# A change to a kernel

A Trainium2 kernel in raw Bass. Each change is traced through the code before it is run; then its result is given, and at the end why.

## The inputs

From the reference program:

~~~python
D_MODEL = 1024
BATCH = 1
SEQ = 512
DEPTH = 2
N_A = DEPTH // 2
N_B = DEPTH - N_A
N_VRES = max(N_A - 1, 0)
HEAD_DIM = 64
N_HEADS = D_MODEL // HEAD_DIM
D_FF = 4 * D_MODEL
DECAY_LORA = 64
AAA_LORA = 64
MV_LORA = 32
GATE_LORA = 160
Q_BLOCK = 128
N_MOD = 6
NORM_EPS = 1e-6
GN_EPS = 64e-5
L2_EPS = 1e-12
CTX_LEN = 256
GRID_W = 64
N_MIXERS = 2
EXPAND = 2
D_INNER = EXPAND * D_MODEL
MLSTM_HEADS = 4
MLSTM_HEAD_DIM = D_INNER // MLSTM_HEADS
CHUNK = 64
CONV_K = 3
FOURIER_GROUPS = 8
FOURIER_GROUP_DIM = D_INNER // FOURIER_GROUPS
N_MLSTM_LAYERS = (DEPTH + 1) // 2
N_FOURIER_LAYERS = DEPTH // 2
LAST_MLSTM = ((DEPTH - 1) // N_MIXERS) * N_MIXERS
EPS = 1e-6
H = MLSTM_HEADS
DH = MLSTM_HEAD_DIM
_drawn_inputs = setup_inputs
def setup_inputs(seed=0):
    out = dict(first_inputs(seed))
    for name, value in second_inputs(seed + 1).items():
        if name != "x":
            out[name + "_2"] = value
    return out
def setup_inputs(seed=0):
    import zlib
    import numpy as np
    out = dict(_drawn_inputs(seed))
    spreads = {}
    factors = {'rw_w1': 8.0,
     'rw_w2': 8.0,
     'rw_kk': 3.925,
     'rw_ka': 3.745,
     'rw_lnw': 4.175,
     'rw_lnb': 6.234,
     'kv_norm_g': 8.0,
     'kv_mod_b': 8.0,
     'kv_kg': 8.0,
     'fx_qg': 8.0,
     'm_conv_b_2': 2.97,
     'm_b_i_2': 8.0}
    for name, (base, spread) in spreads.items():
        noise = np.random.default_rng([zlib.crc32(name.encode()), seed]).standard_normal(out[name].shape)
        drawn = base * np.exp(spread * noise) if base else spread * noise
        out[name] = __import__('jax').numpy.asarray(drawn.astype(out[name].dtype))
    for name, factor in factors.items():
        out[name] = (out[name] * factor).astype(out[name].dtype)
    return out
~~~

## The kernel

This version passes the check below. Parts that the changes do not touch are left out, as marked.

~~~python
from contextlib import ExitStack
import numpy as np
import concourse.bass as bass
from concourse import mybir
F32 = mybir.dt.float32
F32R = mybir.dt.float32r
ACT = mybir.ActivationFunctionType
ALU = mybir.AluOpType
AX = mybir.AxisListType
ds = bass.ds
P = 128
T = 512
D = 1024
KT = D // P
# ... lines 15 to 19 left out
CH = 64
# ... lines 21 to 28 left out
NORM_EPS, GN_EPS = 1e-6, 64e-5
# ... lines 30 to 32 left out
def blocks(w, width=256, kt=8):
# ... lines 34 to 37 left out
    out = np.zeros((b.shape[0], P, BLK), w.dtype)
    out[:, :, :kt * width] = b
    return out
def padded(w, rows, n):
    out = np.zeros((rows, n), np.asarray(w).dtype)
    out[:w.shape[0], :w.shape[1]] = w
    return out
def stream(x):
# ... lines 46 to 50 left out
    lora_w, lora_a = np.zeros((1, P, BLK), np.float32), np.zeros((1, P, BLK), np.float32)
    lora_w[0, :64, :D] = x["rw_w2"][0]
    lora_a[0, 64:, :D] = x["rw_a2"][0]
    a1 = np.zeros((D, P), np.float32)
# ... lines 55 to 75 left out
    made = [("made", f"qk{h}", np.zeros((1, P, BLK), np.float32)) for h in range(4)]
# ... lines 77 to 85 left out
def head_weights(x):
    wif = np.asarray(x["m_w_if_2"][0])
    gate = np.zeros((4, P, 12, GW), wif.dtype)
# ... lines 89 to 101 left out
def vectors(x):
# ... lines 103 to 120 left out
    bias = np.zeros((P, 1), np.float32)
    for d in range(2):
        bias[64 * d:64 * d + 4, 0] = x["m_b_i_2"][0, d]
        bias[64 * d + 32:64 * d + 36, 0] = x["m_b_f_2"][0, d]
    v["bif"] = bias
# ... lines 126 to 128 left out
def constants():
    c = {}
    i = np.arange(P)
# ... lines 132 to 137 stand in the diff
    c["eye"] = i[:, None] % CH == t[None]
    c["centre"] = np.eye(P) - same / 64
    c["keep"] = np.tile(np.arange(T) % CH != 0, (P, 1))
# ... lines 141 to 145 left out
    c["lows"] = np.where(i[:, None] % 32 < 16, 0.0, -1.0)
    gate_row = 64 * (t[None, :16] // 8) + 32 * (t[None, :16] // 4 % 2) + t[None, :16] % 4
    c["gates"] = np.zeros((P, P))
# ... lines 149 to 156 stand in the diff
    return {k: np.asarray(v, np.float32) for k, v in c.items()}
def folded_channels():
    order = [np.concatenate([np.arange(P), [P], np.arange(2 * P - 1, P, -1)]) + 2 * P * g for g in range(ET // 2)]
# ... lines 160 to 172 left out
def layout(x):
    seq = stream(x)
    vec, con = vectors(x), constants()
    ch, tok = dft_tables()
    query, key, qk_gates, value_gates = head_weights(x)
    arrays = {
        "wst": np.concatenate([b for kind, _, b in seq if kind == "split"]),
        "wqt": query, "wkt": key, "gqk": qk_gates, "gv": value_gates,
        "vec": np.concatenate(list(vec.values()), 1),
        "con": np.concatenate(list(con.values()), 1),
        "xT": np.ascontiguousarray(np.asarray(x["x"])[0].T.reshape(KT, P, T).transpose(1, 0, 2)),
# ... lines 184 to 191 left out
    vat, cat = {}, {}
    for table, parts in ((vat, vec), (cat, con)):
        at = 0
# ... lines 195 to 197 left out
    return arrays, plan, vat, cat
# ... lines 199 to 204 left out
class Engine:
# ... lines 206 to 212 left out
    def up16(self, sem):
        self.made[sem] = self.made.get(sem, 0) + 16
        self.latest = sem
        return sem, 16
# ... lines 217 to 220 left out
    def last(self):
        return self.latest, self.book.base.get(self.latest, 0) + self.made[self.latest]
    def need(self, sem, k=1):
# ... lines 224 to 236 left out
        def at(start, step, i):
            return {s: start.get(s, 0) + (i * step[s] if step[s] else 0) for s in step}
# ... lines 239 to 243 left out
class Signal:
    def __init__(self, label, handle):
        self.label, self.handle, self.base, self.made = label, handle, 0, 0
    def inc(self):
        self.made += 1
        return self.handle, 1
    def dma(self):
        self.made += 16
        return self.handle, 16
    def at(self, n):
        return self.handle, self.base + n
# ... lines 255 to 259 left out
    def sem(self, name):
        if name not in self.sems:
            self.sems[name] = self.ctx.enter_context(self.nc.semaphore(name))
        return self.sems[name]
# ... lines 264 to 284 left out
def program(nc, A, out, plan, vat, cat):
    ctx = ExitStack()
    with ctx:
        book = Book(nc, ctx)
        PE, AC, VE, GP, SP = book.engines
        sem = book.sem
        signal = book.flag
        def fixed(name, shape, dt=F32):
# ... lines 293 to 299 left out
        vec = fixed("vec_sb", [P, A["vec"].shape[1]])
        con = fixed("con_sb", [P, A["con"].shape[1]])
        started = fixed("started", [P, len(LAGGED)])
        mod = [fixed(f"mod{i}", [P, 48]) for i in range(2)]
# ... lines 304 to 306 left out
        coef = fixed("coef", [P, 8, KT])
# ... lines 308 to 316 left out
        def tiles(name, at, n=None, dt=F32, shape=None):
            shape = shape or [P, n, T]
            words = int(np.prod(shape[1:]))
            assert at * T + words <= NT * T, (name, at, words, NT)
            if name not in named:
                named[name] = nc.alloc_sbuf_tensor_at(name, shape, dt, offset=off0 + at * 2048)
            return named[name]
        ps = ctx.enter_context(nc.psum_tensor("ps", [P, 8, 512], F32))
        def V(name, i=None, n=1):
            at, width = vat[name]
            return vec[:, at:at + width] if i is None else vec[:, at + i:at + i + n]
        def C(name):
            at, width = cat[name]
            return con[:, at:at + width]
        ident, ones, head = C("ident"), C("ones"), C("head")
        raws = [kind for kind, _, n in plan for _ in range(n)]
        source, firsts, at = [], {}, {"split": 0, "made": 0}
# ... lines 334 to 347 left out
        def load_weights(sp, upto):
            upto = min(upto, len(raws))
            while sent["dma"] < upto:
                r = sent["dma"]
                if r < RAW:
                    sp.dma_start(wraw[:, r], A["wst"][r]).then_inc(w_full[r], 16)
                    sent["dma"] += 1
                    continue
                if raws[r] == "made":
                    sp.wait_ge(qk_stored, 64 * (source[r] + 1))
                    sp.wait_ge(w_split, r - RAW + 1)
                    sp.dma_start(wraw[:, r % RAW], d_qk[source[r]]).then_inc(w_full[r % RAW], 16)
                    sent["dma"] += 1
                    continue
                n = 1
                while r + n < upto and raws[r + n] == "split":
                    n += 1
                turns, c0, w0 = n // 2, r - RAW + 1, source[r]
                def one(k, i):
                    sp.wait_ge(w_split, c0 + k + 2 * i)
                    sp.dma_start(wraw[:, (r + k) % RAW], A["wst"][ds(w0 + k + 2 * i, 1)].rearrange(
                        "a p c -> (a p) c")).then_inc(w_full[(r + k) % RAW], 16)
                if turns > 1:
                    with sp.Fori(0, turns) as i:
                        one(0, i)
                        one(1, i)
                    rest = range(2 * turns, n)
                else:
                    rest = range(n)
                for k in rest:
                    one(k, 0)
                sent["dma"] += n
# ... lines 380 to 382 left out
        def in_quarters(pool, q, s, f, quarter_high, quarter_split):
            for n in range(4):
                c = slice(n * BLK // 4, (n + 1) * BLK // 4)
                made, count = (quarter_high, n + 1) if n < 3 else (sem("w_high"), q + 1)
                pool.tensor_tensor(whi[:, s, c], wraw[:, f, c], C("zero").broadcast_to([P, BLK // 4]), ALU.add).then_inc(made, 1)
# ... lines 388 to 411 left out
                        o = pool.tensor_tensor(whi[:, s, c], wraw[:, f, c], C("zero").broadcast_to([P, width]), ALU.add)
# ... lines 413 to 535 left out
        sq = tiles("sq", 28, 4)
        stat = fixed("stat", [P, 2, 4])
        def square(e, k, src, squared, summed, ring=None):
            if k >= 4:
                e.wait_ge(*summed.at(k - 3))
            e.activation((sq if ring is None else ring)[:, k % 4], src, ACT.Square).then_inc(*squared.inc())
        def square_sum(e, k, squared, summed, ring=None, to=7, n=4):
            e.wait_ge(*squared.at(k + 1))
            for t in range(n):
                o = e.matmul(ps[:, to, t:t + 1], (sq if ring is None else ring)[:, k % 4, P * t:P * t + P], ones[:, 0:1],
                             start=k == 0 and t == 0, stop=k == KT - 1, skip_group_check=True)
            o.then_inc(*summed.inc())
        def root(e, rooted, at=7):
            e.activation(stat[:, 0], ps[:, at, :4], ACT.Sqrt, bias=C("epsn"), scale=1.0 / D).then_inc(*rooted.inc())
        def inverse_root(e, rooted, inverted):
            e.wait_ge(*rooted.at(1))
            e.reciprocal(stat[:, 1], stat[:, 0]).then_inc(*inverted.inc())
        def spread_root(e, inverted, spread):
            e.wait_ge(*inverted.at(1))
            for t in range(4):
                o = e.matmul(ps[:, 7, P * t:P * t + P], stat[:, 1, t:t + 1].broadcast_to([P, P]), ident,
                             start=True, stop=True)
            o.then_inc(*spread.inc())
        def norm_of_x(gain, shift, fresh=True):
            rooted, inverted, spread = signal("rooted"), signal("inverted"), signal("root_spread")
            scaled, rounded, parted = signal("x_scaled"), signal("x_rounded"), signal("x_parted")
            def on_pe(e):
                if fresh:
                    spread_root(e, inverted, spread)
            def on_act(e, beside=None):
                if fresh:
                    root(e, rooted)
                if beside is not None:
                    beside()
                for k in range(KT):
                    e.wait_ge(*scaled.at(k + 1))
                    e.activation(hh[:, k], ps[:, 4 + k % 3], ACT.Identity, bias=shift(k)).then_inc(*rounded.inc())
            def on_dve(e):
                if fresh:
                    inverse_root(e, rooted, inverted)
                    e.wait_ge(*spread.at(1))
                for k in range(KT + 1):
                    if k < KT:
                        if k >= 3:
                            e.wait_ge(*parted.at(k - 2))
                        e.scalar_tensor_tensor(ps[:, 4 + k % 3], x_sb[:, k], gain(k), ps[:, 7], ALU.mult,
                                               ALU.mult).then_inc(*scaled.inc())
                    if k:
                        e.wait_ge(*rounded.at(k))
                        e.scalar_tensor_tensor(hl[:, k - 1], ps[:, 4 + (k - 1) % 3], shift(k - 1),
                                               hh[:, k - 1].bitcast(F32), ALU.add, ALU.subtract).then_inc(*parted.inc())
            return on_pe, on_act, on_dve, lambda k: [parted.at(k + 1)]
        def gains(e, j, g, scale):
            e.scalar_tensor_tensor(coef[:, j], scale, 1.0, g, ALU.add, ALU.mult).then_inc(*VE.up(sem("dve")))
# ... lines 590 to 593 left out
        def load_query(e, u):
            e.dma_start(query_w[:, u % 2].rearrange("p k c -> p (k c)"), A["wqt"][u]).then_inc(query_in[u % 2], 16)
        def load_key(e, h):
            e.dma_start(key_w.rearrange("p k t -> p (k t)"), A["wkt"][h]).then_inc(key_in, 16)
            e.dma_start(qk_gate_w[:].rearrange("p a k c -> p (a k c)"), A["gqk"][h]).then_inc(qk_gate_in, 16)
# ... lines 599 to 621 left out
        def fold_turn(pe, u, bank_):
            return pe.matmul(ps[:, bank_, P:P + GW], fold_rows[:], C("stack"), start=True, stop=True)
        def qk_read_out(act, u, bank_):
            h, m = u // 4, u % 4
            if m == 0:
                act.wait_ge(qk_gate_in, 16 * (h + 1))
                act.activation(qk_gate_w[:, 1], qk_gate_w[:, 1], ACT.Copy, scale=KS).then_inc(gate_scaled, 1)
# ... lines 629 to 654 left out
                act.wait_ge(fold_read, u + 2)
                act.dma_start(d_fold[h], fold_out[:].rearrange("p m c -> p (m c)")).then_inc(fold_stored, 16)
        x_sb = tiles("x", 0, KT)
# ... lines 658 to 700 stand in the diff
                chain = sem("dve")
                dve.memset(hpad[:, :, 0:1], 0.0).then_inc(*VE.up(chain))
                dve.wait_ge(*row_ready.at(1))
                for n in range(8):
                    dve.wait_ge(*first_in[n].at(16))
# ... lines 706 to 715 stand in the diff
        hid, hidh, hidl = tiles("hid", 0, 1), tiles("hidh", 2, 1, F32R), tiles("hidl", 3, 1, F32R)
        hidg, ksq = tiles("hidg", 0, 2), tiles("ksq", 0, 2)
        sgh, sgl = tiles("sgh", 4, 2, F32R), tiles("sgl", 6, 2, F32R)
# ... lines 719 to 725 left out
                      for n, at in (("a", 17), ("b", 33), ("c", 57)))
        rwkv_inputs = ("wr", "w1a1", "g1", "w2", "wk", "a2", "wv")
        MIX_ORDER = (0, 1, 4, 5, 2, 3)
# ... lines 729 to 735 stand in the diff
            kk_squared, kk_summed = signal("kk_squared"), signal("kk_summed")
            kk_rooted, kk_inverted, kk_spread = signal("kk_rooted"), signal("kk_inverted"), signal("kk_spread")
            gain_made, keys_made, scanned = signal("gain_made"), signal("keys_made"), signal("scanned")
            decays, decayed, step = signal("decays_made"), signal("tile_decayed"), signal("own_step")
            small = signal("small_tables")
# ... lines 741 to 743 left out
            def kkw(k):
                return V("pair", 5 * k)
# ... lines 746 to 751 left out
            def _(sp):
                load_key(sp, 0)
# ... lines 754 to 759 stand in the diff
            @block.tensor
            def _(pe):
                def full(name, n, width, j, after=lambda i: None):
                    buf, first = mix_to[j], KT * MIX_ORDER.index(j)
                    for i in range(n):
                        if i == 0 and width == 256:
                            block_by_tile(pe, firsts[name][1], buf[0], buf[1], lambda k: [mix_ready.at(first + k + 1)])
                        else:
                            block_of(pe, firsts[name][1] + i, 0, buf[0], buf[1], KT, width,
                                     tile_ready=(lambda k: mix_ready.at(first + k + 1)) if i == 0 else None)
                        after(i)
# ... lines 771 to 776 stand in the diff
                        pe.matmul(ps[b:b + GW, 7], C("slide")[:, c:c + GW], ksq[:, k % 2], start=k < 4,
                                  stop=k >= 4).then_inc(*kk_summed.inc())
                def spread(g):
# ... lines 780 to 785 left out
                full("wr", 4, 256, 0)
# ... lines 787 to 790 left out
                full("g1", 1, 256, 5)
# ... lines 792 to 797 left out
                full("wk", 4, 256, 2, lambda i: kk_sums(2 * i - 2, 2 * i - 1) if i else None)
# ... lines 799 to 801 left out
                for n in range(KT):
# ... lines 803 to 805 left out
                    if n == 0:
                        spread(0)
                    if n + 1 < KT:
# ... lines 809 to 817 stand in the diff
                    if n >= 2:
                        dve.wait_ge(*mix_ready.at(n - 1))
                    dve.scalar_tensor_tensor(ps[:, 5 + n % 2], hpad[:, k, :T], V(f"mu{j}", k), ps[:, 3 + n % 2],
# ... lines 821 to 841 left out
                def scan(g):
                    dve.wait_ge(*read_done(12 + g))
                    dve.tensor_tensor_scan(cum[:, g], C("keep"), cum[:, g], 0.0, ALU.mult, ALU.add).then_inc(*scanned.inc())
                def inverse_lengths():
# ... lines 846 to 852 left out
                    dve.scalar_tensor_tensor(kk_rows[:], kk_rows[:].bitcast(F32), C("lows"), kk_len[:], ALU.mult,
                                             ALU.add).then_inc(*kk_inverted.inc())
                def decay(g):
# ... lines 856 to 862 left out
                    else:
                        dve.wait_ge(*small.at(4))
# ... lines 865 to 874 left out
                    stepped(dve.tensor_tensor(chunked(rx), chunked(rx), at, ALU.mult))
                    dve.wait_ge(*step.at(n))
# ... lines 877 to 892 stand in the diff
                dve.tensor_scalar(one_ka, V("pair")[:, 1::5], -1.0, 1.0, ALU.mult, ALU.add).then_inc(*small.inc())
                mixing_all(1, 0)
# ... lines 895 to 897 left out
                    rr = slice(64 * n, 64 * n + 64)
                    hidden_low(n, hid[rr, 0], hidl[rr, 0], hidh[rr, 0])
# ... lines 900 to 905 stand in the diff
                for b in range(2):
                    dve.memset(ep[:, b, :, 0:1], 1.0).then_inc(*small.inc())
                inverse_lengths()
                for g in range(KT):
                    decay(g)
            @block.scalar
# ... lines 912 to 923 stand in the diff
                def round_mix():
                    n = highs[0]
# ... lines 926 to 928 left out
                def high(n):
                    for _ in range(n):
                        if parts_made[0] < len(mixes):
                            keep()
                        round_mix()
                def read_out(dst, func, bias=0.0, rows=slice(0, P)):
                    b = bank()
                    act.wait_ge(*AC.need(acc_ready))
                    act.activation(dst, ps[rows, b], func, bias=bias).then_inc(*AC.up(acc_free[b]))
                def hidden(x, func, hi, rows=slice(0, P)):
                    read_out(x, func, rows=rows)
                    act.wait_ge(*AC.last())
# ... lines 941 to 944 left out
                def pair_of(g):
                    if g >= 2:
                        act.wait_ge(*kk_spread.at(g - 1))
                    two = C("bands")[:, 2 * g:2 * g + 2].rearrange("p (h c) -> p h c", c=1).broadcast_to([P, 2, CH])
                    act.activation(kk_pairs[:, g % 2].rearrange("p (h c) -> p h c", h=2), two, ACT.Copy).then_inc(*kk_paired.inc())
                def decays_of(g):
                    if g:
                        act.wait_ge(*keys_made.at(g))
                    act.activation(ps[:, 4], a_sb[:, g], ACT.Identity, bias=one_ka[:, g:g + 1],
                                   scale=V("pair", 5 * g + 1)).then_inc(*gain_made.inc())
                    if g == 0:
                        act.wait_ge(*small.at(2))
                    act.wait_ge(*scanned.at(g + 1))
                    if g >= 2:
                        act.wait_ge(*decayed.at(2 * (g - 1)))
                    c = cum[:, g].rearrange("p (c t) -> p c t", t=CH)
# ... lines 961 to 976 stand in the diff
                high(4)
                hidden_half(0, ACT.Tanh)
                high(4)
                hidden_half(1, ACT.Copy)
                act.wait_ge(*hid_ready.at(2))
                for n in range(2):
                    high(3)
                    hidden(hidg[:, n], ACT.Sigmoid, sgh[:, n])
                high(2)
                def root_lengths():
                    act.wait_ge(*kk_summed.at(KT))
                    act.activation(kk_len[:], ps[:, 7], ACT.Sqrt).then_inc(*kk_rooted.inc())
                for g in range(KT):
                    read_out(cum[:, g], ACT.Sigmoid, V("w0", g))
                    if g == 3:
# ... lines 992 to 997 stand in the diff
                    read_out(k_sb[:, k], ACT.Copy)
                    act.wait_ge(*AC.last())
                    if k >= 2:
                        act.wait_ge(*kk_summed.at(k - 1))
                    act.activation(ksq[:, k % 2], k_sb[:, k], ACT.Square, scale=kkw(k)).then_inc(*kk_squared.inc())
                for g in range(KT):
                    read_out(a_sb[:, g], ACT.Sigmoid, V("a0", g))
                    if g == 2:
                        root_lengths()
                act.wait_ge(*AC.last())
                decays_of(0)
                decays_of(1)
                for g in range(KT):
                    act.wait_ge(*decays.at(2 * g + 2))
                    read_out(v_sb[:, g], ACT.Copy)
                    if g + 2 < KT:
                        pair_of(g + 2)
# ... lines 1015 to 1048 left out
        def s_units(*pairs):
            return [(("SP", p), "v") for p in pairs]
# ... lines 1051 to 1072 left out
        before = {name: order[i - 7][0] for i, (name, _) in enumerate(order) if i >= 7}
        for p in (5, 6, 7):
            before["SP", p] = "SP", p - 3
            unit_bank["SP", p] = unit_bank["SP", p - 3]
        def linear(e, name, xhi, xlo, part=(0, None), nk=8, width=256, **kw):
# ... lines 1078 to 1084 left out
            def two(f, i):
                for j in range(2):
                    block_of(f, q + j, 2 * i, xhi, xlo, nk, width, **kw)
            PE.loop(e, (hi - lo) // 2, two)
        def one_of(buf, i):
            return buf[:, ds(i, 1)].rearrange("p a t -> p (a t)")
        def add_to_x(e, gate, n=KT):
            def four(f, i):
                for j in range(4):
                    b = bank()
                    f.wait_ge(*VE.need(acc_ready))
                    xt = one_of(x_sb, 4 * i + j)
# ... lines 1097 to 1099 left out
        def add_to_x_once(e, gate, squared, added, spare):
            for m in range(KT):
                b = bank()
                e.wait_ge(*VE.need(acc_ready))
                e.scalar_tensor_tensor(x_sb[:, m], ps[:, b], gate(m), x_sb[:, m], ALU.mult,
# ... lines 1105 to 1113 left out
        def squares_of_x(e, squared, added, spare, beside=None):
            for k in range(KT):
# ... lines 1116 to 1122 left out
                e.activation(square_at(k, spare), x_sb[:, k], ACT.Square).then_inc(*squared.inc())
        def add_square(e, k, squared, added, spare):
            if not 0 < k < KT - 1:
                return
            e.wait_ge(*squared.at(k + 1))
# ... lines 1128 to 1135 left out
        def summed_blocks(e, block, squared, added, summed, beside=None):
# ... lines 1137 to 1142 left out
            e.wait_ge(*squared.at(KT))
            sum_of(e, sq_last, 0, False, True).then_inc(*summed.inc())
        yg = tiles("yg", 24, 2)
        phase_start()
        with nc.Block() as block:
# ... lines 1148 to 1152 left out
            inverted, inv_out, inv_in = signal("blocks_inverted"), signal("inverse_out"), signal("inverse_in")
# ... lines 1154 to 1159 left out
            squared, added, summed = signal("x_squared"), signal("square_added"), signal("square_summed")
            row_in, row_ready = signal("cond_row_in"), signal("cond_row_ready")
# ... lines 1162 to 1164 left out
            def load_cond(e, n):
                if n >= 8:
                    e.wait_ge(*cond_used.at(n - 7))
                e.dma_start(cond_w[n % 8][:].rearrange("p m k -> p (m k)"),
                            A["wcond"][MOD0 + 8 + n]).then_inc(*cond_in[n % 8].dma())
            def project_sync(sp):
# ... lines 1171 to 1175 left out
                sp.wait_ge(*by_dve.at(nth["SP", 3][1]))
                sp.dma_start(row[:], A["crow"][0]).then_inc(*row_in.dma())
                sp.wait_ge(*by_dve.at(nth["SP", 7][1]))
# ... lines 1179 to 1183 left out
            def gate_tile(pe, n):
                pe.wait_ge(*by_dve.at(nth["SP" if n < 2 else "Y", n if n < 2 else 4 + n][1]))
                block_of(pe, firsts["g2"][1], 0, sgh, sgl, 2, D, m0=n, mn=1, tell=n == 0)
            def project_tensor(pe):
                block_of(pe, firsts["g2"][1], 0, sgh, sgl, 2, D, m0=4, mn=4, tell=False)
                pe.wait_ge(*by_dve.at(nth["SP", 7][1]))
# ... lines 1190 to 1201 left out
            def project_scalar(act):
                for k in range(KT):
                    act.wait_ge(*AC.need(acc_free[k % NACC]))
                    act.activation(hh[:, k], yg[:, k % 2], ACT.Copy).then_inc(*AC.up(sem("rounded")))
                    if k == 5:
                        act.wait_ge(*row_in.at(16))
                        act.wait_ge(*by_dve.at(nth["SP", 7][1]))
                        act.activation(row_at, row[:], ACT.Silu).then_inc(*row_ready.inc())
                qk_read_out(act, 7, 6)
                act.dma_start(x_sb[:], A["xT"]).then_inc(*AC.up16(sem("x_again")))
# ... lines 1212 to 1216 left out
            def project_vector(dve, finish):
                chain = sem("dve")
                def cond_block(n):
                    if n == 0:
                        dve.wait_ge(*row_ready.at(1))
# ... lines 1222 to 1227 left out
                for k in range(KT + 1):
                    if k < KT:
# ... lines 1230 to 1233 left out
                        dve.wait_ge(*by_dve.at(nth["SP", k][1]))
# ... lines 1235 to 1245 left out
                dve.scalar_tensor_tensor(gate, gate, 1.0, V("modb0", 16, 8), ALU.add, ALU.add).then_inc(*VE.up(chain))
                dve.wait_ge(*VE.last())
                dve.wait_ge(*VE.need(sem("x_again"), 16))
                for m in range(KT):
# ... lines 1250 to 1257 left out
                    if m == 4:
                        dve.wait_ge(*cond_used.at(12))
                        dve.tensor_tensor(mod[0][:, 24:40], mod[0][:, 24:40], V("modb0", 24, 16), ALU.add).then_inc(*VE.up(chain))
                        dve.wait_ge(*VE.last())
# ... lines 1262 to 1265 left out
            def _(sp):
                def bonus_out(d):
                    sp.wait_ge(*by_dve.at(nth["BS", 2 * d + 1][1]))
                    sp.dma_start(d_vb[:, 2 * d:2 * d + 2], arena[:, 65 + 2 * d:67 + 2 * d]).then_inc(*vb_out[d].dma())
                def blocks_out(hf):
                    sp.wait_ge(*by_dve.at(nth["GB", 4 * hf + 3, 1][1]))
                    src = arena[:, A_t(4 * hf):A_t(4 * hf) + 4].rearrange("p a (i t) -> p (a i) t", t=CH)
                    for q in range(4):
                        dst = d_blk[hf, 32 * q:32 * q + 32].rearrange("i (s t) -> s i t", t=32)
                        sp.dma_start(dst, src[32 * q:32 * q + 32, :, 32 * (q % 2):32 * (q % 2) + 32]).then_inc(*blk_out.dma())
                def blocks_in(hf):
                    sp.wait_ge(*blk_out.at(64 * (hf + 1)))
                    sp.dma_start(tt.rearrange("p s t -> p (s t)"), d_blk[hf]).then_inc(*blk_in.dma())
                def inverse_back(hf):
                    sp.wait_ge(*inverted.at(hf + 1))
                    sp.dma_start(d_inv[hf], tt.rearrange("p s t -> p (s t)")).then_inc(*inv_out.dma())
                    sp.dma_start(d_turn[hf], tn.rearrange("p s t -> p (s t)")).then_inc(*inv_out.dma())
# ... lines 1283 to 1286 left out
                    for q in range(4):
                        src = d_inv[hf, 32 * q:32 * q + 32].rearrange("i (s t) -> s i t", t=32)
                        sp.dma_start(dst[32 * q:32 * q + 32, :, 32 * (q % 2):32 * (q % 2) + 32], src).then_inc(*inv_in.dma())
                    for q in (0, 2):
                        src = d_turn[hf, 32 * q:32 * q + 32].rearrange("i (s t) -> s i t", t=32)
                        sp.dma_start(t11[hf][32 * q:32 * q + 32].rearrange("p (i t) -> p i t", t=32),
                                     src).then_inc(*inv_in.dma())
# ... lines 1294 to 1305 left out
                sp.dma_start(arena[:, 25:33], d_vb).then_inc(*vb_in.dma())
# ... lines 1307 to 1311 left out
            def _(pool):
# ... lines 1313 to 1315 left out
                for hf in HALVES:
# ... lines 1317 to 1325 left out
                    pool.tensor_copy(tn, tt.rearrange("p s t -> p t s")).then_inc(*inverted.inc())
# ... lines 1327 to 1559 left out
            def _(act):
# ... lines 1561 to 1607 left out
                def y_squares(hf):
                    for p in range(4 * hf, 4 * hf + 4):
# ... lines 1610 to 1612 left out
                        act.activation(ysq[:, p % 2], arena[:, YV_t(p)], ACT.Square).then_inc(*y_squared.inc())
                    act.wait_ge(*y_summed.at(4 * hf + 4))
                    act.activation(ylen, ps[:, 7, P * hf:P * hf + P], ACT.Sqrt, bias=C("epsg"),
                                   scale=1.0 / 64).then_inc(*y_rooted.inc())
                def y_pairs():
                    act.wait_ge(*vb_out[3].at(16))
                    for p in range(KT):
                        two = C("heads")[:, 2 * p:2 * p + 2].rearrange("p (h c) -> p h c", c=1).broadcast_to([P, 2, CH])
                        act.activation(ypairs[:, p].rearrange("p (h c) -> p h c", h=2), two, ACT.Copy).then_inc(*y_paired.inc())
# ... lines 1622 to 1730 left out
                        taken(dve.scalar_tensor_tensor(r_sb[:, p], ps[:, unit_bank["SP", p]], V("pair", 5 * p + 4),
                                                       arena[:, 25 + p], ALU.add, ALU.add))
# ... lines 1733 to 1775 left out
        def mlp_phase(layer, gain_no, context=False):
# ... lines 1777 to 1779 left out
            with nc.Block() as block:
                norm_pe, norm_act, norm_dve, normed = norm_of_x(lambda k: coef[:, gain_no, k:k + 1],
                                                                lambda k: mod[layer][:, 24 + k:25 + k])
                squared, added, summed = signal("x_squared"), signal("square_added"), signal("square_summed")
# ... lines 1784 to 1788 left out
                row_in, row_ready = signal("cond_row_in"), signal("cond_row_ready")
# ... lines 1790 to 1793 left out
                def load_cond(act, n):
                    if n >= 2:
                        act.wait_ge(*cond_used.at(n - 1))
                    act.dma_start(cond_w[n % 2][:].rearrange("p m k -> p (m k)"),
                                  A["wcond"][cond_from[layer][n]]).then_inc(*cond_in[n % 2].dma())
# ... lines 1799 to 2085 left out
        with nc.Block() as block:
# ... lines 2087 to 2091 left out
            squared, summed = [signal("q_squared"), signal("k_squared")], [signal("q_summed"), signal("k_summed")]
            rooted, inverted, root_high = signal("qk_rooted"), signal("qk_inverted"), signal("root_high")
# ... lines 2094 to 2096 left out
            inverse, spread = signal("sum_inverse"), signal("sum_spread")
            x_squared, x_added, x_summed = signal("x_squared"), signal("square_added"), signal("square_summed")
# ... lines 2099 to 2114 left out
            def _(pe):
# ... lines 2116 to 2127 left out
                def scale(i, j):
                    if i >= 2:
                        pe.wait_ge(*(gated if j else weighted).at(i - 1))
                    elif i:
                        pe.wait_ge(*pair_normed.at(j + 1))
                    pe.matmul(ps[:, VALUES if j else SPREAD], pair_rows[:, i], rms_split[:, j], start=True,
                              stop=True).then_inc(*gain_spread.inc())
# ... lines 2135 to 2215 left out
            def _(act):
# ... lines 2217 to 2226 left out
                def root_of(j):
                    act.wait_ge(*summed[j].at(2))
                    act.activation(lengths[j][:], ps[:, 5 + j], ACT.Sqrt, bias=C("epsn"),
                                   scale=1.0 / 64).then_inc(*rooted.inc())
# ... lines 2231 to 2406 left out
        with nc.Block() as block:
# ... lines 2408 to 2415 left out
            rooted, inverted = signal("rooted"), signal("inverted")
# ... lines 2417 to 2419 left out
            scaled, rounded, parted = signal("h_scaled"), signal("h_rounded"), signal("h_parted")
# ... lines 2421 to 2463 left out
            def _(pe):
# ... lines 2465 to 2490 left out
                def passes(to, j, m, k, part, begins):
                    wh, wl = (w[:, (first + j) % SPL].rearrange("p (k c) -> p k c", k=KT)[:, k, P * m:P * m + P] for w in (whi, wlo))
                    for n, (w, x) in enumerate(((wh, h2h), (wh, h2l), (wl, h2h))):
                        o = pe.matmul(to, w, x[:, k, part], start=begins and n == 0, stop=k == KT - 1 and n == 2,
                                      skip_group_check=True)
# ... lines 2496 to 2573 left out
            def _(act):
# ... lines 2575 to 2595 left out
                def value_read(h, n):
# ... lines 2597 to 2601 left out
                    act.activation(vsb[:, n], ps[:, b], ACT.Identity, bias=vsum[:, n:n + 1],
                                   scale=512.0).then_inc(*AC.up(acc_taken))
# ... lines 2604 to 2607 left out
                def round_h(n):
                    src, gain, norm, shift, k, part, width = h_of(n)
# ... lines 2610 to 2673 left out
            def _(dve):
                def scale_h(n):
                    src, gain, norm, shift, k, part, width = h_of(n)
# ... lines 2677 to 2680 left out
                def part_h(n):
                    src, gain, norm, shift, k, part, width = h_of(n)
# ... lines 2683 to 2826 left out
        def wide_out(e, name, y_low, squared, added, summed, kept=None):
# ... lines 2828 to 2846 left out
        with nc.Block() as block:
# ... lines 2848 to 2852 left out
            x_back, squared = signal("x_back"), signal("x_squared")
            kept_spread, x_final = signal("kept_root_spread"), signal("x_final")
            added, summed = signal("square_added"), signal("square_summed")
# ... lines 2856 to 2892 left out
            def _(pe):
                def spread(i, n):
# ... lines 2895 to 2898 left out
                    pe.matmul(ps[:, 6 + n], one, nmax[rr], start=True, stop=True).then_inc(*PE.up(sem("spread")))
# ... lines 2900 to 3012 left out
            def _(act):
                def spread_taken(n):
                    act.wait_ge(*AC.need(sem("spread")))
# ... lines 3016 to 3091 left out
                def deviation(bank_):
                    act.wait_ge(*AC.need(sem("h_square_used"), 2))
                    act.activation(stat[:, 0], ps[:, bank_, :4], ACT.Sqrt, bias=C("epsn"),
                                   scale=1.0 / 512).then_inc(*AC.up(sem("h_dev")))
# ... lines 3096 to 3277 left out
        with nc.Block() as block:
# ... lines 3279 to 3285 left out
            squared, added, summed = signal("x_squared"), signal("square_added"), signal("square_summed")
# ... lines 3287 to 3465 left out
        with nc.Block() as block:
            rooted, inverted, spread = signal("rooted"), signal("inverted"), signal("root_spread")
# ... lines 3468 to 3487 left out
def kernel(**inputs):
# ... lines 3489 to 3491 left out
    arrays, plan, vat, cat = layout(x)
    nc = bacc.Bacc("TRN2", target_bir_lowering=False, num_devices=1, dynamic_dma_scratch_size=512)
    A = {n: nc.dram_tensor(n, a.shape, F32, kind="ExternalInput").ap() for n, a in arrays.items()}
# ... lines 3495 to 3499 left out
~~~

## The check

Each version is built for the chip and then run in the instruction-level simulator with its race detector on. The run must end, and the outputs must be finite and agree with the reference within bounds. A version can fail by a data race, a semaphore race, a deadlock, NaN or inf, wrong values, a read of memory that it has not written, or a refusal by the build. The simulator fills memory that was never written with NaN and refuses most reads of bytes that still belong to an earlier tile.

## Change 1, to the kernel above

~~~diff
--- before.py
+++ after.py
@@ -132,6 +132,8 @@
     same = i[:, None] // 64 == i[None] // 64
     c["ident"] = np.eye(P)
     c["ones"] = np.ones((P, P))
+    c["epsn"] = np.full((P, 1), NORM_EPS)
+    c["zero"] = np.zeros((P, 1))
     c["head"] = same * 1.0
     t = np.arange(CH)
     c["mrec"] = np.concatenate([i[:, None] % CH < t[None], i[:, None] % CH <= t[None]], 1)
@@ -149,8 +151,6 @@
     for j in range(4):
         c["gates"][GW * j + np.arange(16), gate_row[0]] = 1.0
     c["later"] = np.where(i[:, None] <= i[None], 0.0, -1e30)
-    c["epsn"] = np.full((P, 1), NORM_EPS)
-    c["zero"] = np.zeros((P, 1))
     c["epsg"] = np.full((P, 1), GN_EPS)
     c["stack"] = i[:, None] % GW == np.arange(GW)[None]
     c["half"] = (i[:, None] % 32 == 0) & (i[:, None] // 64 == np.arange(2)[None])
@@ -658,43 +658,66 @@
         hpad = tiles("hpad", 8, shape=[P, KT, T + 1])
         phase_start()
         with nc.Block() as block:
-            squared, summed = signal("x_squared"), signal("square_summed")
+            squared, summed, paired = signal("x_squared"), signal("square_summed"), signal("squares_paired")
             rooted, inverted, spread = signal("rooted"), signal("inverted"), signal("root_spread")
-            row_ready, row_in = signal("cond_row_ready"), signal("cond_row_in")
+            row_ready, row_in, root_laid = signal("cond_row_ready"), signal("cond_row_in"), signal("root_laid")
+            x_normed = signal("x_normed")
+            x_in = [signal(f"x_in{j}") for j in range(4)]
             first_in = [signal(f"first_in{n}") for n in range(8)]
             first_w = [tiles(f"first_w{n}", 33 + 4 * n, shape=[P, 2, D]) for n in range(8)]
             first_row = tiles("first_row", 65, shape=[P, D])
+            root_rows = tiles("root_rows", 67, shape=[P, T])
             row_at = ps[:, 4:6].rearrange("p b t -> p (b t)")
+            early = cat["zero"][0] + 1
             @block.sync
             def _(sp):
-                sp.dma_start(vec[:], A["vec"]).then_inc(*SP.up16(sem("vec_loaded")))
-                sp.dma_start(con[:], A["con"]).then_inc(*SP.up16(sem("con_loaded")))
+                sp.dma_start(con[:, :early], A["con"][:, :early]).then_inc(*SP.up16(sem("con_loaded")))
                 for n in range(8):
                     sp.dma_start(first_w[n][:].rearrange("p m k -> p (m k)"), A["wcond"][MOD0 + n]).then_inc(*first_in[n].dma())
+                sp.dma_start(vec[:], A["vec"]).then_inc(*SP.up16(sem("vec_loaded")))
+                load_weights(sp, 1)
+                sp.dma_start(con[:, early:], A["con"][:, early:]).then_inc(*SP.up16(sem("con_loaded")))
                 load_weights(sp, RAW)
-                sp.wait_ge(sem("vec_loaded"), 16)
-                sp.wait_ge(sem("con_loaded"), 16)
-                sp.wait_ge(sem("x_loaded"), 16)
             @block.gpsimd
             def _(pool):
                 for k, name in enumerate(LAGGED):
                     pool.memset(started[:, k:k + 1], 0.0).then_inc(*GP.up(sem(name)))
+                for j in range(4):
+                    pool.wait_ge(*squared.at(2 * j + 2))
+                    two = 2 * (j % 2)
+                    pool.tensor_tensor(sq[:, two], sq[:, two], sq[:, two + 1], ALU.add).then_inc(*paired.inc())
+                pool.wait_ge(*root_laid.at(1))
+                for k in range(KT):
+                    pool.tensor_tensor(x_sb[:, k], x_sb[:, k], root_rows[:], ALU.mult).then_inc(*x_normed.inc())
+                pool.wait_ge(*x_normed.at(KT))
             @block.scalar
             def _(act):
                 act.dma_start(first_row[:], A["crow"][0]).then_inc(*row_in.dma())
-                act.dma_start(x_sb[:], A["xT"]).then_inc(*AC.up16(sem("x_loaded")))
+                for j in range(4):
+                    act.dma_start(x_sb[:, 2 * j:2 * j + 2], A["xT"][:, 2 * j:2 * j + 2]).then_inc(*x_in[j].dma())
                 act.wait_ge(*row_in.at(16))
                 act.activation(row_at, first_row[:], ACT.Silu).then_inc(*row_ready.inc())
-                act.wait_ge(sem("x_loaded"), 16)
                 for k in range(KT):
-                    square(act, k, x_sb[:, k], squared, summed)
-                act.wait_ge(*summed.at(KT))
+                    if k % 2 == 0:
+                        act.wait_ge(*x_in[k // 2].at(16))
+                        if k >= 4:
+                            act.wait_ge(*summed.at(k // 2 - 1))
+                    act.activation(sq[:, k % 4], x_sb[:, k], ACT.Square).then_inc(*squared.inc())
+                act.wait_ge(sem("con_loaded"), 16)
+                act.activation(stat[:, 0, 0:1], C("zero"), ACT.Sqrt)
+                act.wait_ge(*summed.at(4))
                 root(act, rooted)
+                act.wait_ge(*spread.at(1))
+                act.activation(root_rows[:], ps[:, 7], ACT.Copy).then_inc(*root_laid.inc())
             @block.tensor
             def _(pe):
                 pe.wait_ge(sem("con_loaded"), 16)
-                for k in range(KT):
-                    square_sum(pe, k, squared, summed)
+                for j in range(4):
+                    pe.wait_ge(*paired.at(j + 1))
+                    for t in range(4):
+                        o = pe.matmul(ps[:, 7, t:t + 1], sq[:, 2 * (j % 2), P * t:P * t + P], ones[:, 0:1],
+                                      start=j == 0 and t == 0, stop=j == 3, skip_group_check=True)
+                    o.then_inc(*summed.inc())
                 spread_root(pe, inverted, spread)
             @block.vector
             def _(dve):
@@ -706,10 +729,13 @@
                     for m in range(2):
                         dve.scalar_tensor_tensor(first_w[n][:, m], first_w[n][:, m], 1.0, row_at, ALU.mult, ALU.mult,
                                                  accum_out=mod[0][:, 2 * n + m:2 * n + m + 1]).then_inc(*VE.up(chain))
-                inverse_root(dve, rooted, inverted)
+                        if (n, m) == (3, 0):
+                            inverse_root(dve, rooted, inverted)
                 dve.wait_ge(*VE.last())
                 dve.wait_ge(*VE.need(sem("vec_loaded"), 16))
                 dve.tensor_tensor(mod[0][:, :16], mod[0][:, :16], V("modb0", 0, 16), ALU.add).then_inc(*VE.up(chain))
+                dve.wait_ge(*VE.last())
+                gains(dve, 0, V("nmix0"), mod[0][:, 8:16])
         small_sb = tiles("small_sb", 73, shape=[P, T])
         stay, one_ka = small_sb[:, :6 * KT], small_sb[:, 192:192 + KT]
         kk_pairs = tiles("kk_pairs", 73, shape=[P, T], dt=F32R)[:, 200:456].rearrange("p (s c) -> p s c", s=2)
@@ -729,7 +755,7 @@
         phase_start()
         with nc.Block() as block:
             turn["banks"] = 3
-            scaled, shifted = signal("x_scaled"), signal("x_shifted")
+            shifted_even, shifted_odd = signal("even_x_shifted"), signal("odd_x_shifted")
             own_part, mixed = signal("own_part_made"), signal("mixed")
             mix_high, mix_ready = signal("mix_high"), signal("mix_ready")
             hid_high, hid_ready = signal("hid_high"), signal("hid_ready")
@@ -754,6 +780,7 @@
                 load_query(sp, 0)
                 load_query(sp, 1)
                 load_weights(sp, ahead(*rwkv_inputs)[0] - 1)
+                sp.wait_ge(sem("con_loaded"), 32)
             @block.gpsimd
             def _(pool):
                 split_weights(pool, ahead(*rwkv_inputs)[1] - 1, 4)
@@ -771,6 +798,7 @@
                 def kk_sums(*tiles_):
                     if not tiles_[0]:
                         pe.wait_ge(fold_read, 1)
+                        pe.wait_ge(sem("con_loaded"), 32)
                     pe.wait_ge(*kk_squared.at(tiles_[-1] + 1))
                     for k in tiles_:
                         b, c = GW * (k % 4), 14 - 2 * k
@@ -809,9 +837,9 @@
                         spread(n + 1)
             @block.vector
             def _(dve):
-                def scale(k):
-                    dve.scalar_tensor_tensor(x_sb[:, k], x_sb[:, k], coef[:, 0, k:k + 1], ps[:, 7], ALU.mult,
-                                             ALU.mult).then_inc(*scaled.inc())
+                def shift(k):
+                    dve.tensor_scalar(hpad[:, k, 1:], x_sb[:, k], coef[:, 0, k:k + 1], mod[0][:, k:k + 1], ALU.mult,
+                                      ALU.add).then_inc(*shifted_odd.inc())
                 def mixing(n):
                     j, k = mixes[n]
                     dve.wait_ge(*own_part.at(n + 1))
@@ -877,16 +905,13 @@
                     m = stepped(dve.tensor_tensor(ps[:, 5], ps[:, 5], ax, ALU.mult))
                     dve.wait_ge(*step.at(m))
                     dve.tensor_tensor(ax, ps[:, 5], en[:, g % 2], ALU.mult).then_inc(*decayed.inc())
-                gains(dve, 0, V("nmix0"), mod[0][:, 8:16])
                 mu0 = vat["mu0"][0]
                 dve.tensor_scalar(stay, vec[:, mu0:mu0 + 6 * KT], -1.0, 1.0, ALU.mult, ALU.add).then_inc(*small.inc())
-                dve.wait_ge(*VE.last())
-                for k in range(3):
-                    scale(k)
+                shift(1)
                 for n in range(KT):
                     mixing(n)
-                    if n + 3 < KT:
-                        scale(n + 3)
+                    if n % 2 == 0 and n + 3 < KT:
+                        shift(n + 3)
                     if n:
                         mix_low(n - 1)
                 mix_low(KT - 1)
@@ -900,6 +925,7 @@
                 mixing_all(2, 1)
                 for n in range(2):
                     hidden_low(2 + n, hidg[:, n], sgl[:, n], sgh[:, n])
+                dve.wait_ge(sem("con_loaded"), 32)
                 for g in range(KT):
                     scan(g)
                 mixing_all(3, 3)
@@ -912,12 +938,12 @@
             def _(act):
                 parts_made, highs = [0], [0]
                 def shift(k):
-                    act.wait_ge(*scaled.at(k + 1))
-                    act.activation(hpad[:, k, 1:], x_sb[:, k], ACT.Identity, bias=mod[0][:, k:k + 1]).then_inc(*shifted.inc())
+                    act.activation(hpad[:, k, 1:], x_sb[:, k], ACT.Identity, bias=mod[0][:, k:k + 1],
+                                   scale=coef[:, 0, k:k + 1]).then_inc(*shifted_even.inc())
                 def keep():
                     j, k = mixes[parts_made[0]]
                     if parts_made[0] < KT:
-                        act.wait_ge(*shifted.at(k + 1))
+                        act.wait_ge(*(shifted_odd if k % 2 else shifted_even).at(k // 2 + 1))
                     act.activation(ps[:, 3 + parts_made[0] % 2], hpad[:, k, 1:], ACT.Copy,
                                    scale=stay[:, KT * j + k:KT * j + k + 1]).then_inc(*own_part.inc())
                     parts_made[0] += 1
@@ -961,16 +987,15 @@
                     act.activation(ep[:, g % 2, :, 1:], c, ACT.Exp, scale=-HALF).then_inc(*decays.inc())
                     act.activation(wend[:, NC * g:NC * g + NC], c[:, :, CH - 1], ACT.Exp, scale=-HALF)
                     act.activation(en[:, g % 2], cum[:, g], ACT.Exp, scale=HALF).then_inc(*decays.inc())
-                pair_of(0)
-                pair_of(1)
-                act.wait_ge(*small.at(1))
                 for k in range(KT):
-                    shift(k)
+                    if k % 2 == 0:
+                        shift(k)
+                    if k == 0:
+                        act.wait_ge(*small.at(1))
+                    keep()
                     if k:
-                        keep()
-                    if k >= 2:
                         round_mix()
-                high(2)
+                high(1)
                 for k in range(KT):
                     high(2)
                     read_out(r_sb[:, k], ACT.Copy)
@@ -992,6 +1017,9 @@
                         qk_read_out(act, 0, 7)
                     elif g == 6:
                         fold_read_out(act, 0, 7)
+                act.wait_ge(sem("con_loaded"), 32)
+                pair_of(0)
+                pair_of(1)
                 act.wait_ge(*hid_ready.at(4))
                 for k in range(KT):
                     high(1)
~~~

### Trace

1. The diff, in order.
- `constants`: `epsn` and `zero` move up behind `ident` and `ones`.
- Block 1 signals: adds `paired`, `root_laid`, `x_normed`, `x_in[0..3]`, the tile `root_rows` at 67, and `early`.
- Block 1 SP: `con` now arrives in two DMAs, both incrementing `con_loaded`. `vec` comes later, and the three closing waits go.
- Block 1 Pool: pair sums in `sq`, then `x_sb` times `root_rows`.
- Block 1 ACT: `x` in four DMAs, squares, a dummy Sqrt into `stat`, and a copy of bank 7.
- Block 1 PE: four sums into bank 7.
- Block 1 DVE: `inverse_root` moves inside the loop and `gains` moves here.
- Block 2: `shift` is split between DVE (odd k) and ACT (even k). Waits for `con_loaded` at 32 are added on SP, PE, DVE and ACT, and `pair_of(0)` and `pair_of(1)` move later.

2. Constants. The order is `ident` 0..127, `ones` 128..255, `epsn` 256, `zero` 257, so `early = cat["zero"][0] + 1` is 258. The first DMA carries everything that block 1 takes from `con`: `ones[:, 0:1]` and `ident` on PE, `epsn` and `zero` on ACT. The contents are unaltered, and `C(name)` finds each by its column, so the move is harmless.

3. Squares and pairs.
- ACT at k=0 waits `x_in[0]` at 16 and writes sq0; k=1 writes sq1. Pool j=0 waits `squared` 2, sums into sq0 and raises `paired` to 1. PE j=0 reads sq0 and raises `summed` to 1.
- ACT at k=4 waits `summed` 1 and rewrites sq0, which PE has read. sq1, rewritten at k=5, was read by Pool before `paired` 1, hence before `summed` 1.
- k=6 waits `summed` 2 for sq2 and sq3. The last trip is j=3: `squared` 8, then sq2 into bank 7 with `stop`, `summed` 4.
- The clear happens at j=0, t=0 only. Columns 1 to 3 then find clear bits and overwrite, and later j accumulate. The sum is right.

4. Could the root chain lock? ACT waits `summed` 4, then root gives `rooted`. DVE reaches `inverse_root` after (3,0), which needs `row_ready` and `first_in[3]`, both issued without dependence on the root. It raises `inverted`; PE spreads into bank 7; ACT waits `spread` and copies to `root_rows`; Pool waits `root_laid`. No link returns to an earlier one.

5. Operands. Pool touches only `sq`, `x_sb` and `root_rows`, all SBUF. `first_w7` covers 61..64, `first_row` 65..66 and `root_rows` 67, so they are disjoint. DVE reads banks 4 and 5 while PE and ACT use 7. The dummy Sqrt and `root` both write `stat` on ACT, whose queue is strict FIFO, and DVE waits on `rooted` from the later one. No reader takes the dummy value.

6. `con_loaded`. SP issues `con[:, :early]` with `SP.up16(sem("con_loaded"))`, then eight `first_w` loads, `vec`, `load_weights(sp, 1)` (r=0 below RAW, so no wait), then `con[:, early:]` with another 16 on the same semaphore. Does anything on SP hold the second DMA until the first has completed, or until PE has passed its wait? There is no `wait_ge` between them. PE runs `pe.wait_ge(sem("con_loaded"), 16)` and ACT runs the same. The Trainium skill's DMA page says that completion is not FIFO per issuing engine, and that with two DMAs in flight on one semaphore the increments of the later can fill the count of the earlier. So 16 can be reached by, say, 10 increments of the first and 6 of the second, while part of `ones` or `ident` is still missing. The eight `first_in` and four `x_in` each have their own semaphore; `con_loaded` does not. This is a wait that different increments can meet.

7. Could the distance between the two DMAs close it? Eight loads lie between them on the queue, which makes the mix unlikely in time, but issue order is no completion order and no wait stands there. The suspicion stays open as a semaphore race.

8. The rest of `con` in block 2. Block 1 no longer waits for it, so each user needs 32. `C("keep")` in `scan` and `C("lows")` later follow DVE's new wait. `C("bands")` in `pair_of` follows ACT's. `C("slide")` in `kk_sums` follows PE's. What of `fold_turn`, which reads `C("stack")` on PE? `stack` lies after `epsg`, so it comes with the second DMA. Its call is left out. Yet `kk_sums` does `pe.wait_ge(fold_read, 1)` before `pe.wait_ge(sem("con_loaded"), 32)`, and ACT runs `fold_read_out(act, 0, 7)` at g == 6, ahead of its own wait for 32. This suggests that fold 0 is multiplied before PE has waited for 32, a possible data race on `con`. The deciding call is not printed, so it ranks second.

9. `shift`. `coef` and `mod[0]` are made in block 1, with `gains` after `dve.wait_ge(*VE.last())`. DVE does shift(1) first, then after n=0 shift(3), n=2 shift(5), n=4 shift(7): `shifted_odd` reaches 4. ACT does k=0, 2, 4, 6: `shifted_even` reaches 4. `keep` for k=5 waits odd at 3, given after mixing(2). ACT has by then kept 0 to 4, so mixing(2), needing `own_part` 3, proceeds. For k=7, odd 4 follows mixing(4), needing `own_part` 5, kept already. No lock here.

10. ACT counts. The loop keeps 8 tiles and rounds for k=1..7, which is 7; `high(1)` then adds one keep and one round. The earlier form kept 7 and rounded 6 before `high(2)`, which also gave 9 kept and 8 rounded. The totals agree. `stay` is waited for through `small` 1 at k == 0, before the first `keep`.

11. Weighing. The arithmetic, slots, banks and chains hold. The certain fault is the pair of unordered DMAs on `con_loaded` with waits at 16, present on every schedule and met at the first wait in block 1. The possible early read of `stack` comes later. The forecast is a semaphore race, with a data race on `con` as the next candidate.

Verdict before the run: it fails with a semaphore race (chance of passing: 12 in 100).

### Result

The version failed with a semaphore race.

~~~text
SemaphoreRace: SP (I-80) increments semaphore 146:con_loaded from 16 to 32 and is not ordered after PE (I-138)'s wait for it >= 16, which can be met by SP (I-69) (incremented it to 16) and also by this update: on hardware the wait may pass after either.
~~~

## Trying a fix

Step 6 found it: I-69 and I-138 are likely the `con[:, :early]` load and PE's wait, and I-80, raising `con_loaded` from 16 to 32, the later load. SP must await 16 before issuing that load. Step 8's likely early `stack` read needs PE's 32 before `g1`.

~~~diff
--- before.py
+++ after.py
@@ -677,4 +677,5 @@
                 sp.dma_start(vec[:], A["vec"]).then_inc(*SP.up16(sem("vec_loaded")))
                 load_weights(sp, 1)
+                sp.wait_ge(sem("con_loaded"), 16)
                 sp.dma_start(con[:, early:], A["con"][:, early:]).then_inc(*SP.up16(sem("con_loaded")))
                 load_weights(sp, RAW)
@@ -799,5 +800,4 @@
                     if not tiles_[0]:
                         pe.wait_ge(fold_read, 1)
-                        pe.wait_ge(sem("con_loaded"), 32)
                     pe.wait_ge(*kk_squared.at(tiles_[-1] + 1))
                     for k in tiles_:
@@ -817,4 +817,5 @@
                     block_of(pe, firsts["w1a1"][1], 0, buf[0], buf[1], KT, 256, m0=n, mn=1, tell=n == 0,
                              tile_ready=lambda k: mix_ready.at(first + k + 1))
+                pe.wait_ge(sem("con_loaded"), 32)
                 full("g1", 1, 256, 5)
                 pe.wait_ge(*hid_ready.at(2))
~~~

The second load is now issued only after the first has given its 16, so its increment follows everything that the waits of PE and ACT counted. The totals stay 16 and 32, no semaphore is added, and neither moved wait depends on later work. The remaining risk is another left-out reader of the late columns, or a second fault at the boundary of the two blocks, which the first message hid. Chance of passing: 77 in 100.

The patched version failed with a data race.

~~~text
RaceCondition: Single-core race (core 0)
WRITE(stat) without proper synchronization with prior op WRITE(stat) which is Activation instruction #15, but this WRITE is only synchronized with Activation instructions through #14.
Prior Instruction I-131 : ACT Activation wait:S[con_loaded]>=16 out=[dt.float32@stat_set:[[8, 128], [1, 1]]] in=[dt.float32@con_sb_set+257:[[1732, 128], [1, 1]], 0, 1, 0] func=ActivationFunctionType.Sqrt 
Current Instruction I-133 : ACT Activation wait:S[square_summed]>=4 out=[dt.float32@stat_set:[[8, 128], [1, 4]]] in=[dt.float32@ps_set+3584:[[4096, 128], [1, 4]], dt.float32@con_sb_set+256:[[1732, 128], [1, 1]], 0.0009765625, 0] func=ActivationFunctionType.Sqrt  update:S[rooted]++1
~~~

### A second try, on top of the first

The first fault is gone, and another that it hid now shows. I-131 is the dummy `act.activation(stat[:, 0, 0:1], C("zero"), ACT.Sqrt)`, Activation instruction #15. I-133 is the one in `root`, which writes `stat[:, 0]`, four columns that include the dummy's one. The dummy raises no semaphore. I-133 waits only for `square_summed` at 4, which follows from the eight squares, so ACT is synchronized through #14 and not #15. Queue order, on which step 5 relied, does not count as completion of the earlier write. The change set this off with the dummy line. One repair is a completion that `root` awaits. `squared` stands at 8 there and Pool waits for at most 8, so the dummy can make it 9, and ACT can wait for `KT + 1` without a new semaphore.

~~~diff
--- before.py
+++ after.py
@@ -706,6 +706,7 @@
                     act.activation(sq[:, k % 4], x_sb[:, k], ACT.Square).then_inc(*squared.inc())
                 act.wait_ge(sem("con_loaded"), 16)
-                act.activation(stat[:, 0, 0:1], C("zero"), ACT.Sqrt)
+                act.activation(stat[:, 0, 0:1], C("zero"), ACT.Sqrt).then_inc(*squared.inc())
                 act.wait_ge(*summed.at(4))
+                act.wait_ge(*squared.at(KT + 1))
                 root(act, rooted)
                 act.wait_ge(*spread.at(1))
~~~

The dummy's write must now complete before `root` writes the same column, so the two writes are ordered. Its increment comes after the eight squares on the same engine, and Pool's last wait counts exactly those eight, so that wait keeps its meaning. The new wait depends only on ACT's own finished work and cannot lock. Unseen code in the second block may still hold a further race, such as a read near the block boundary. Chance of passing: 77 in 100.

The patched version passed the check.

The passing run confirms the orders on `con_loaded` and `stat`; it was not run on a chip. Both faults are cured. SP gives up overlapping the two `con` loads. Moving PE's wait before `g1` guesses at left-out lines; a `stack` fault is unproven. "SP must await 16" is too strong, since a separate semaphore would serve. "Neither moved wait" miscounts: one wait was moved, one added.

## Why change 1 failed

An increment that a wait did not count is safe when it is ordered after that wait or after the increments that the wait counted. The Trainium skill's page on DMA bandwidth and descriptors adds that engines finish independently, and that two DMAs in flight on one semaphore can fill the count before the first has landed. A chip could therefore let PE or ACT read unloaded columns of `con`. Before the change one DMA alone raised `con_loaded`, so 16 meant the whole table. ACT's wait at 16 before the dummy Sqrt had the same shape as PE's.

The second fault has its own rule in the check: `root`'s write on ACT must be ordered after the completion of the dummy's overlapping write, and ACT's queue order alone does not supply that. Before the change `root` was the only printed writer of `stat[:, 0]` in that block.

On a chip: not run.

The trace in hindsight. The forecast of a semaphore race was right, and step 6 decided it.

Step 7 is false where it says "Eight loads lie between them on the queue". There are ten: eight `first_w`, `vec`, and one from `load_weights(sp, 1)`.

Step 5 is false where it says that Pool touches only `sq`, `x_sb` and `root_rows`: Pool also writes `started` with its memsets, though nothing turned on that. Step 5 also closed the two writes of `stat` by queue order alone. The run after the first try refused them, so step 11 was wrong that the chains hold, and the next fault was a data race on `stat`, not on `con`.

Step 8's doubt about `C("stack")` rested on an unprinted call. The patched version moves PE's wait ahead of `g1`, so its pass does not settle the doubt.

To carry over. When one load is split into two DMAs, check whether any wait for the first part's count uses a semaphore that the second part also raises without an ordering wait between them; a wait before the second DMA or separate semaphores remove the ambiguity. Let a dummy activation write bytes that nothing else uses, or order the next write of those bytes after its completion, even when both run on ACT.
